# A change to a kernel

A Trainium2 kernel in raw Bass. Each change is traced through the code before it is run; then its result is given, and at the end why.

## The inputs

From the reference program:

~~~python
D_MODEL = 1024
BATCH = 1
SEQ = 256
DEPTH = 2
N_META = 16
HEAD_DIM = 64
N_Q_HEADS = 8
N_KV_HEADS = 2
GROUP = N_Q_HEADS // N_KV_HEADS
ATTN_WIDTH = N_Q_HEADS * HEAD_DIM
KV_WIDTH = N_KV_HEADS * HEAD_DIM
WINDOW = 128
BLOCK = 128
CONV_CH = D_MODEL // 2
CONV_WIDTH = 31
N_BUCKETS = 32
MAX_DISTANCE = 128
D_FF = 2816
N_EXPERTS = 8
TOP_K = 2
D_EXPERT = 1408
N_DENSE = (DEPTH + 1) // 2
N_MOE = DEPTH // 2
ALPHA = (2 * DEPTH) ** 0.25
BETA = (8 * DEPTH) ** -0.25
LN_EPS = 1e-5
Q_END = ATTN_WIDTH
K_END = Q_END + KV_WIDTH
V_END = K_END + KV_WIDTH
GLU_END = V_END + 2 * CONV_CH
GA_END = GLU_END + D_MODEL
GC_END = GA_END + D_MODEL
IN_WIDTH = GC_END
GRID_W = 64
CTX_LEN = 256
N_MIXERS = 2
N_HEADS = 16
HEAD_DIM_2 = D_MODEL // N_HEADS
NA_KH = 8
NA_KW = 16
NA_QCB = NA_KW
NA_KCB = 2 * NA_KW
WA_KV_HEADS = 4
WA_GROUPS = N_HEADS // WA_KV_HEADS
WA_WINDOW = 128
WA_BLOCK = 128
FFN_RES = 0.5
ROPE_BASE = 10000.0
N_MOD = 9
ALPHA_2 = (2 * DEPTH) ** 0.25
NEG_INF = -1e30
def setup_inputs(seed=0):
    out = dict(first_inputs(seed))
    for name, value in second_inputs(seed + 1).items():
        if name != "x":
            out[name + "_2"] = value
    return out
def setup_inputs(seed=0):
    import zlib
    import numpy as np
    out = dict(_drawn_inputs(seed))
    spreads = {}
    factors = {'conv_b': 4.659,
     'conv_ln_g': 14.112,
     'conv_ln_b': 26.286,
     'sinks': 23.664,
     'ctx_2': 121.39,
     'b_mod_2': 7.934,
     'na_rpb_2': 64.0,
     'wa_sinks_2': 143.894,
     'rel_bias': 2.817,
     'c_ctx_2': 3.21}
    for name, (base, spread) in spreads.items():
        noise = np.random.default_rng([zlib.crc32(name.encode()), seed]).standard_normal(out[name].shape)
        drawn = base * np.exp(spread * noise) if base else spread * noise
        out[name] = __import__('jax').numpy.asarray(drawn.astype(out[name].dtype))
    for name, factor in factors.items():
        out[name] = (out[name] * factor).astype(out[name].dtype)
    return out
~~~

## The kernel

This version passes the check below. Parts that the changes do not touch are left out, as marked.

~~~python
import math
from contextlib import ExitStack, nullcontext
import numpy as np
import concourse.bass as bass
import concourse.mybir as mybir
F32 = mybir.dt.float32
F32R = mybir.dt.float32r
U32 = mybir.dt.uint32
ACT = mybir.ActivationFunctionType
ALU = mybir.AluOpType
AX_X = mybir.AxisListType.X
P = 128
D = 1024
KC = D // P
NMETA, SEQ, CTX = 16, 256, 256
# ... lines 16 to 23 left out
D_EXP = 1408
KH = D_EXP // P
DOWN_CUT = 6
N_EXP = 8
CONVC = 512
KCV = CONVC // P
TAPS = 31
# ... lines 31 to 43 left out
BANK_SETS = 4
LAT, CTXT, BOTH = (NMETA, SEQ), (L1, CTX), (NMETA, T2)
FIRST_UPS = 8
W_STEP = 2048
WIN_TILES = [3, 4, 5, 6, 0, 1, 2] + list(range(7, 15))
# ... lines 49 to 56 stand in the diff
C_ID, C_PERM, C_COS, C_SIN = 0, 128, 256, 512
C_NAM, C_WAM, C_IOTA, C_END = 768, 832, 1344, 1352
# ... lines 59 to 64 left out
V_DW = V_CB + 8
V_BM = V_DW + 2 * KCV * TAPS
V_END = V_BM + 144
# ... lines 68 to 101 left out
class Phase:
    def __init__(self, name, prev, kinds, cols, steps=None):
        self.name, self.prev, self.next, self.kinds, self.cols, self.steps = name, prev, None, kinds, cols, steps
# ... lines 105 to 109 left out
        self.p0, self.pieces = self.piece(0, 0), PIECES * self.n
# ... lines 111 to 116 left out
    def bank(self, s):
        if self.name.startswith("win") and s >= GATES_FROM:
# ... lines 119 to 124 stand in the diff
        return self.d0 + d if kind == "d" else self.a0 + len(self.kinds[:s]) - d
    def loads(self, s):
# ... lines 127 to 144 left out
def expert_steps(first):
    first_ups = FIRST_UPS
    steps = [("u", 0, k, r) for r in first for k in range(first_ups)]
# ... lines 148 to 157 left out
def plan():
    ph = {}
    prev = None
    def add(name, kinds, cols=None, steps=None):
# ... lines 162 to 170 left out
            add_steps("ffn", "d", whole_experts(2, (0, L1)))
        else:
            add_steps("moe", "d", whole_experts(N_EXP, LAT))
    eight = list(range(8))
    add_steps("fa0", "d", expert_steps([CTXT, LAT]))
    add_steps("naqkv", "a", linear_steps(eight * 2 + list(range(8, 12)), [LAT] * 8 + [CTXT] * 8 + [BOTH] * 4))
    add_steps("wo0", "d", linear_steps(list(range(4)) * 2, [LAT] * 4 + [CTXT] * 4))
    add_steps("fb0", "d", expert_steps([LAT, CTXT]))
# ... lines 179 to 186 left out
        self.name, self.half, self.source, self.host, self.first = name, half, ph[source], ph[host], first
# ... lines 188 to 192 left out
        self.layer, self.idx = {"b1": (0, 0), "2a0": (0, 3), "2n0": (0, 6), "2b0": (1, 0), "2a1": (1, 3)}[name]
        self.table = ["2a0", "2n0", "2b0", "2a1", "b1"].index(name)
        self.gcol = {"2a0": V_B, "2n0": V_B + 16, "2b0": V_B + 32, "2a1": V_B + 48, "b1": V_LN2 + 16}[name]
    def base(self, c=0):
# ... lines 197 to 209 left out
    last = {n: ph[n].n - KH - KC for n in ("fa0", "fb0", "fa1")}
# ... lines 211 to 215 left out
class Tally:
    def __init__(self, sem):
        self.sem, self.n, self.off = sem, 0, 0
    def inc(self, ins, by=1):
        self.n += by
        ins.then_inc(self.sem, by)
        return ins
    @property
    def value(self):
        return self.n + self.off
def build(nc, ins, out):
    ph = plan()
    halves = half_norms(ph)
    def hosted(p, s):
        for hn in halves:
# ... lines 231 to 234 left out
    with ctx:
# ... lines 236 to 244 left out
        ULF = sb("UL", [P, KC * TALL], F32R)
# ... lines 246 to 252 stand in the diff
        VEC = sb("VEC", [P, V_END])
        MOD = sb("MOD", [P, 2, MOD_STEPS, 2])
        RT = sb("RT", [P, KC, N_EXP])
        CC = sb("CC", [P, KC, 2])
        SCF = sb("SCF", [P, KC, 2])
# ... lines 258 to 264 left out
        NM = sb("NM", [P, 8])
        NMX = sb("NMX", [P, 8])
        DEN = sb("DEN", [P, 8])
# ... lines 268 to 277 left out
        AB = sb("AB", [P, 5, 2, 2, KC])
        GA = sb("GA", [P, 5, 2 * KC])
        with ExitStack() as region:
            HIDH = sb("HIDH", [P, KH, T2], F32R, region)
            HIDL = sb("HIDL", [P, KH, T2], F32R, region)
            SILHT = sb("SILHT", [P, 4, T2], where=region)
# ... lines 284 to 290 stand in the diff
            QKV = sb("QKV", [P, 24, T2], where=region)
# ... lines 292 to 312 left out
        PSA = ctx.enter_context(nc.psum_tensor("PS", [P, 8, 512], F32))
        PS = [PSA[:, b, :] for b in range(8)]
# ... lines 315 to 317 left out
        mod_rows = nc.dram_tensor("mod_rows", (4, 2, MOD_STEPS, 256), F32, kind="Internal").ap()
        na_bias = nc.dram_tensor("na_bias", (8, 2, 64, 2, 2, SEQ), F32, kind="Internal").ap()
        IDENT = CST[:, C_ID:C_ID + P]
# ... lines 321 to 327 left out
        s_pc = sem("s_pc")
        s_mr = [sem(f"s_mr{b}") for b in range(2)]
        s_mrl = sem("s_mrl")
        s_mw = [sem(f"s_mw{b}") for b in range(2)]
        s_mpc = sem("s_mpc")
        s_mev = sem("s_mev")
        s_mrt = sem("s_mrt")
        s_eva = sem("s_eva")
        s_evd = sem("s_evd")
        s_ms = sem("s_ms")
        s_uh = sem("s_uh")
        s_ul = sem("s_ul")
# ... lines 340 to 351 left out
        s_dve = sem("s_dve")
# ... lines 353 to 372 left out
        s_b1 = sem("s_b1")
# ... lines 374 to 385 left out
        s_mod = sem("s_mod")
# ... lines 387 to 389 left out
        s_tab = sem("s_tab")
# ... lines 391 to 402 left out
        U_BEFORE = ["win0", "ffn", "win1", "moe", "fa0", "fa0.1", "naqkv", "naqkv.1", "fb0", "fb0.1", "fa1", "fa1.1",
                    "waqkv", "waqkv.1", "fb1"]
        U_IDX = {n: k for k, n in enumerate(U_BEFORE)}
        for hn in halves:
# ... lines 407 to 412 left out
        LN_BASE, base = {}, 0
# ... lines 414 to 419 left out
        SIL_BASE, base = {}, 0
# ... lines 421 to 423 left out
        HID_BASE, base = {}, 0
# ... lines 425 to 471 left out
        def slot_units(a, t):
            it, r = divmod(t, 4)
            half, r = divmod(r, 2)
            own = ([1, 0] if r == 0 else [2]) if len(a.qts) == 3 else [r]
            units = []
            for x, qt in enumerate(own):
                k0, nk = a.keys[qt]
                at = (0, 0) if x == 0 else (SEQ, 3 * P)
                tiles = [j for j, (c, n) in enumerate(a.vt) if c + n <= nk]
# ... lines 481 to 490 left out
        def vec(col, n=1):
            return VEC[:, col:col + n]
        def mod(layer, idx, c, s):
            t = layer * 72 + idx * KC + c
            return MOD[:, s, t // 2, t % 2:t % 2 + 1]
        STREAM = [(NMETA, SEQ), (L1, CTX)]
        def pair_banks(p, s):
            b, n = p.bank(s), p.steps[s][3][1] if p.steps else SEQ
# ... lines 499 to 510 stand in the diff
            return lambda k: uh[:, k, at:at + n], lambda k: ul[:, k, at:at + n]
        def hid_cols(r):
            at = max(r[0] - NMETA, 0)
            return slice(at, at + r[1])
        def expert_step(s):
            return divmod(s, KH + KC)
        def up_number(p, s):
            return sum(t == "u" for t, _, _, _ in p.steps[:s])
        def hid_made(p, s):
            _, e, _, r = p.steps[s]
# ... lines 521 to 525 left out
        def _(sp):
            def load(p, s, src):
                if p.first + s >= RAW_SLOTS:
                    sp.wait_ge(s_lo, p.raw_user(s))
                sp.dma_start(RAW[:, p.raw(s), 0:p.cols[s]], src).then_inc(s_raw[p.raw(s)], 16)
            def straight(name, w, k0=0):
# ... lines 532 to 544 stand in the diff
                    pieces = [(0, 0, NMETA)] + ([(1, NMETA, nk - NMETA)] if q else [])
                    for v, k0, n in pieces:
                        src = bass.AP(tensor=bias_rows.tensor, offset=v * BW + L1 - q0 + k0,
                                      ap=[[2 * BW - 1, nq], [2 * P * BW, 8], [1, n]])
                        sp.dma_start(B1[q][0:nq, :, k0:k0 + n], src).then_inc(s_b1, 16)
            for i in range(DEPTH):
                if i == 0:
                    sp.dma_start(H[:, :, 0:L1], ins["tokens"]).then_inc(s_x, 16)
# ... lines 553 to 561 left out
                    in_steps("ffn", 0)
                else:
                    in_steps("moe", 2)
# ... lines 565 to 587 left out
                    in_steps("fb0", 2 + N_EXP + 2)
# ... lines 589 to 594 left out
        def _(pool):
# ... lines 596 to 603 left out
            def window_bias():
                pool.dma_start(rpb_rows, ins["na_rpb"].to_broadcast([64, RPB_LEN])).then_inc(s_rpb, 16)
# ... lines 606 to 613 left out
            def bias_row_copies(layer):
                if layer == 0:
                    pool.wait_ge(s_brow, 4)
                    pool.dma_start(bias_row.rearrange("h a w -> h (a w)"), BROW[:, :]).then_inc(s_browd, 16)
                    pool.wait_ge(s_browd, 16)
                    pool.dma_start(bias_rows, bias_row.to_broadcast([8, P, 2 * BW])).then_inc(s_browd, 16)
            for i in range(DEPTH):
                if i == 1:
                    pool.wait_ge(s_pc, ph["win1"].p0)
                pool.memset(HPAD[:, :, 0:TAPS - 1], 0.0).then_inc(s_ms, 1)
                pool.wait_ge(s_ms, 4 + i)
                for half in range(2):
                    other = 1 - half
                    pool.memset(KZ[other * HD:other * HD + HD, half, :], 0.0).then_inc(s_zero, 1)
                    pool.wait_ge(s_zero, 4 * i + 2 * half + 1)
                    pool.memset(VZ[:, half, :].rearrange("p (j d) -> p j d", d=P)[:, :, other * HD:other * HD + HD], 0.0)\
                        .then_inc(s_zero, 1)
# ... lines 631 to 642 stand in the diff
                    if c >= 4:
                        pool.wait_ge(s_ul, KC * U_IDX[name] + c - 3)
                    for st, (t0, nt) in enumerate(STREAM):
                        if t0 < NMETA + n:
# ... lines 647 to 663 stand in the diff
                        sh = MOD[:, st, t:t + KC // 2, :].rearrange("p a b -> p (a b)")
                        pool.tensor_tensor(AB[:, hn.table, st, 1, :], AB[:, hn.table, st, 1, :], sh, ALU.add)
                    pool.tensor_scalar(GA[:, hn.table, :], vec(hn.gcol, 2 * KC), ALPHA, None, ALU.mult).then_inc(s_tab, 1)
            def half_sums(hn):
                s1, s2, cols = TMP[:, 0, hn.t], TMP[:, 1, hn.t], slice(hn.c0, hn.c0 + SEQ)
                per = KC - 1
                pool.wait_ge(s_evd, hn.chunk_ready(1))
                pool.tensor_tensor(s1, H[:, 0, cols], H[:, 1, cols], ALU.add).then_inc(s_s1p, 1)
                for c in range(2, KC):
                    pool.wait_ge(s_evd, hn.chunk_ready(c))
                    pool.wait_ge(s_s1p, per * hn.q + c - 1)
                    pool.tensor_tensor(s1, s1, H[:, c, cols], ALU.add).then_inc(s_s1p, 1)
# ... lines 676 to 682 left out
            def half_residual(hn):
                pool.wait_ge(s_rstd, hn.q + 1)
                for c in range(KC):
                    x = H[:, c, hn.c0:hn.c0 + SEQ]
                    pool.wait_ge(s_hva, hn.base(c + 1))
                    pool.tensor_tensor(x, x, RSTD[:, hn.t], ALU.mult).then_inc(s_hz, 1)
                    pool.wait_ge(s_hz, hn.base(c + 1))
                    pool.tensor_scalar(x, x, GA[:, hn.table, c:c + 1], GA[:, hn.table, KC + c:KC + c + 1],
                                       ALU.mult, ALU.add).then_inc(s_hnew, 1)
            def two_halves(name):
                both = [hn for hn in halves if hn.name == name]
                for hn in both:
                    half_sums(hn)
# ... lines 696 to 703 stand in the diff
                pool.tensor_scalar(TMP[:, c % 4, 0:CTX], H[:, c, L1:TALL], mod(0, 1, c, 1), mod(0, 0, c, 1),
                                   ALU.mult, ALU.add).then_inc(s_um, 1)
            for c in range(KC):
                x = H[:, c, L1:TALL]
                pool.tensor_scalar(x, x, ALPHA, None, ALU.mult).then_inc(s_hnew, 1)
            pool.wait_ge(s_ul, KC * (U_IDX["fa0"] + 1))
            two_halves("b1")
            two_halves("2a0")
            a = atts["na"]
            mask = CST[:, C_NAM:C_NAM + 64].rearrange("p (a k) -> p a k", a=1).to_broadcast([P, 16, 64])
            for it in range(a.inner):
# ... lines 715 to 722 stand in the diff
            def piece_product(p, s, h, groups, arrives=None):
# ... lines 724 to 728 left out
                for g, x in order:
# ... lines 730 to 735 left out
                    halves = [(0, n)] if n < T2 else [(0, SEQ), (SEQ, T2)]
# ... lines 737 to 747 left out
            def all_evacuated(p):
                if p.a0:
                    pe.wait_ge(s_eva, p.a0)
                if p.d0:
                    pe.wait_ge(s_evd, p.d0)
            def pair_step(p, s, xh, xl, made=None, beside=None):
                begin(p, s)
                for h in range(PIECES):
                    groups = []
                    for j in range(2):
                        if p.steps:
                            ps, shared = pair_banks(p, s)[j], p.steps[s][3][1] == SEQ
                        else:
                            ps, shared = PS[p.bank(s) + j][:, 0:xh(0).shape[1]], False
                        groups.append((ps, [(x * 256 + j * P, xh(4 * h + x), xl(4 * h + x)) for x in range(4)],
                                       h == 0 and not (shared and j), h == 1 and not (shared and j == 0)))
# ... lines 764 to 792 stand in the diff
                    for t in range(2):
                        for k in range(KC):
                            last = pe.matmul(PS[5][:, 8 * t:8 * t + 8], H[:, k, NMETA + t * P:NMETA + (t + 1) * P],
                                             RT[:, k, :], start=(k == 0), stop=(k == KC - 1))
                    last.then_inc(s_rt, 1)
                elif s in (5, 7):
                    pe.wait_ge(s_gate, 2 + s // 6)
                    pe.wait_ge(s_cb, 2 * (s // 6))
                    for b in range(2):
                        for t in range(2):
                            for e in range(2):
                                last = pe.matmul(PS[5 + 2 * b][:, e * SEQ + t * P:e * SEQ + (t + 1) * P],
                                                 CBB[b][:, t, e, :], IDENT, start=True, stop=True)
                    last.then_inc(s_cbp, 1)
# ... lines 807 to 822 left out
            def in_steps(name):
                p = ph[name]
                seen = []
                for s, (t, e, k, (c0, n)) in enumerate(p.steps):
                    if t == "u":
                        u = None
                        if name != "wo0" and (c0, n) not in seen and len(seen) < 2:
                            u = s_ul, KC * U_IDX[name + (".1" if seen else "")]
                            seen.append((c0, n))
                            if (c0, n) == BOTH:
                                seen.append(None)
                        pair_step(p, s, *inputs(p, (c0, n)), u)
                    else:
# ... lines 836 to 838 left out
                        for h, ks in enumerate((range(DOWN_CUT), range(DOWN_CUT, KH))):
# ... lines 840 to 849 stand in the diff
                    if name == "waqkv" and s in ROPE_STEPS:
# ... lines 851 to 860 left out
            def norm(name, src, ones, c0, n, sm, there, between=None):
                b0, cs = LN_BASE[name], (KCV if name.startswith("cv") else KC)
# ... lines 863 to 1014 left out
            for i in range(DEPTH):
# ... lines 1016 to 1027 left out
                for s in range(p.n):
                    if s >= 2:
                        pe.wait_ge(s_evd, p.evacs("d", s - 1))
                    for b in range(2):
                        groups = [(PS[4 * (s % 2) + 2 * m + b][:, 0:n],
                                   [(k * 256 + m * P, UH1[:, 4 * b + k, c0:c0 + n], UL1[:, 4 * b + k, c0:c0 + n])
                                    for k in range(KCV)], True, True) for m in range(2)]
                        there = (s_mixl, (KCV + KC) * i) if b else (s_atl, atts[f"b{i}"].it0)
# ... lines 1036 to 1046 stand in the diff
            pe.wait_ge(s_eva, ph["naqkv"].evacs("a"))
            attention("na")
            pe.wait_ge(s_atl, atts["na"].it0 + 8)
            in_steps("wo0")
            in_steps("fb0")
            in_steps("fa1")
            in_steps("waqkv")
            pe.wait_ge(s_eva, ph["waqkv"].evacs("a"))
# ... lines 1055 to 1062 left out
        def _(act):
# ... lines 1064 to 1087 left out
            def norm(name, src, dst, gcol, c0, n, func=ACT.Identity, u=None, between=None, beside=None):
                b0, cs = LN_BASE[name], (KCV if name.startswith("cv") else KC)
# ... lines 1090 to 1103 left out
                for c in range(cs + lag):
                    if c < cs:
                        act.wait_ge(s_nrm, b0 + c + 1)
                        act.activation(dst[:, c, c0:c0 + n], src[:, c, c0:c0 + n], func,
                                       bias=vec(gcol + cs + c), scale=vec(gcol + c)).then_inc(s_ln, 1)
                    if c >= lag and make:
                        make(c - lag)
            def plain_u(name, c0, n, ln):
                def make(c):
                    act.wait_ge(s_ln, LN_BASE[ln] + c + 1)
                    act.activation(UH2[:, c, 0:n] if name == "moe" else UH1[:, c, c0:c0 + n], H[:, c, c0:c0 + n], ACT.Copy).then_inc(s_uh, 1)
                return 1, make
            def modulated_u(name, c0, n):
                def make(c):
                    act.wait_ge(s_um, UM_IDX[name] * KC + c + 1)
                    act.activation(UH2[:, c, 0:n], TMP[:, c % 4, 0:n], ACT.Copy).then_inc(s_uh, 1)
                return 2, make
            def scale_h(name, c0, n):
                act.wait_ge(s_ul, KC * (U_IDX[name] + 1))
# ... lines 1123 to 1146 stand in the diff
            def half_norm(hn, j):
                cols = slice(hn.c0, hn.c0 + SEQ)
                for c in range(*hn.squares.get(j, (0, 0))):
                    act.wait_ge(s_ctr, hn.base(c + 1))
                    if c >= 4:
# ... lines 1152 to 1157 stand in the diff
                for c in range(*hn.make.get(j, (0, 0))[0:2]):
                    act.wait_ge(s_hva, hn.base(c + 1))
                    act.activation(UH2[:, c, hn.t], TMP[:, 2 + c % 2, hn.t], ACT.Identity,
                                   bias=AB[:, hn.table, hn.half, 1, c:c + 1]).then_inc(s_uh, 1)
            def routing(s):
                if s == 2:
                    scale_h("moe", NMETA, SEQ)
                elif s == 3:
                    act.wait_ge(s_gate, 1)
                    act.activation(GT[:, :, 1:2], GT[:, :, 0:1], ACT.Exp).then_inc(s_gexp, 1)
                elif s in (6, 8):
                    act.wait_ge(s_cbp, 1 + s // 8)
                    for b in range(2):
                        e = 4 * (s // 8) + 2 * b
                        act.activation(CB[:, e:e + 2, :].rearrange("p a t -> p (a t)"), PS[5 + 2 * b][:, :],
                                       ACT.Copy).then_inc(s_cb, 1)
            def in_steps(name, copies=None):
                p = ph[name]
                for s, (t, _, k, (c0, n)) in enumerate(p.steps):
                    if copies:
# ... lines 1178 to 1181 left out
                        act.activation(dsts[1], pair_banks(p, s)[1], ACT.Copy, scale=scale).then_inc(s_eva, 1)
                        ahead(p, s, (1,))
                    elif t == "u" and name != "wo0":
# ... lines 1185 to 1190 left out
                        ahead(p, s, (1,))
                        act.wait_ge(s_evd, p.evacs("d", s + 1))
# ... lines 1193 to 1202 stand in the diff
            def qkv_copies(name):
                queries = 4
                def copies(s):
                    _, _, k, (c0, n) = ph[name].steps[s]
                    r = slice(c0 - NMETA, c0 - NMETA + n)
                    return (QKV[:, 2 * k, r], QKV[:, 2 * k + 1, r]), SCALE if k < queries else 1.0
                return copies
            def copy_step(p, s, dsts, n, scale=1.0):
# ... lines 1211 to 1213 left out
                act.activation(dsts[1], PS[p.bank(s) + 1][:, 0:n], ACT.Copy, scale=scale).then_inc(s_eva, 1)
                ahead(p, s, (1,))
            def first_attention(i):
# ... lines 1217 to 1225 left out
                def exps(t):
                    act.wait_ge(s_sb, a.unit0 + t + 1)
                    for b, it, half, qt, nk, _, at, _ in slot_units(a, t):
                        nq = a.qts[qt][1]
                        act.activation(SB1[0:nq, t % 4, at:at + nk], PS[4 + t % 2][0:nq, at:at + nk], ACT.Exp,
                                       bias=NM[0:nq, b:b + 1], accum_out=DEN[0:nq, b:b + 1])
                        last = act.activation(ESK[0:nq, b:b + 1], SK1[0:nq, a.layer, 2 * it + half:2 * it + half + 1], ACT.Exp,
                                              bias=NM[0:nq, b:b + 1])
# ... lines 1234 to 1316 left out
            for i in range(DEPTH):
# ... lines 1318 to 1371 left out
                for s in range(4):
                    ahead(p, s)
                    for m in range(2):
                        act.wait_ge(s_mix, KC * i + 2 * s + m + 1)
                        act.activation(MIXH[:, 2 * s + m, c0:c0 + n], TMP[:, 2 + m, 0:n], ACT.Copy).then_inc(s_mixh, 1)
# ... lines 1377 to 1379 left out
                nm = "moe" if i else "ffn"
                norm(f"a{i}", H, H, V_LN1 + 16 * i, c0, n, u=plain_u(nm, c0, n, f"a{i}"))
                if i == 0:
                    scale_h(nm, c0, n)
# ... lines 1384 to 1392 stand in the diff
            in_steps("fa1")
# ... lines 1394 to 1402 left out
        def _(dve):
            own = Tally(s_dve)
            def link(ins):
                own.inc(ins)
                dve.wait_ge(s_dve, own.value)
# ... lines 1408 to 1417 left out
            def norm(name, src, c0, n, u=None, between=None, beside=None):
                b0, cs = LN_BASE[name], (KCV if name.startswith("cv") else KC)
# ... lines 1420 to 1429 left out
                for c in range(cs + lag):
                    if c < cs:
                        x = src[:, c, c0:c0 + n]
                        dve.tensor_tensor(x, x, RSTD[:, 0:n], ALU.mult).then_inc(s_nrm, 1)
# ... lines 1434 to 1437 left out
            def low_u(name, c0, n):
                modulated = name in UM_IDX
                def make(c):
                    dve.wait_ge(s_uh, KC * U_IDX[name] + c + 1)
                    full = TMP[:, c % 4, 0:n] if modulated else H[:, c, c0:c0 + n]
                    uh, ul = (UH2[:, c, 0:n], UL2[:, c, 0:n]) if name in ("moe", "fb1") else (UH1[:, c, c0:c0 + n], UL1[:, c, c0:c0 + n])
# ... lines 1444 to 1476 stand in the diff
                                      ALU.subtract).then_inc(s_ul, 1)
# ... lines 1478 to 1483 stand in the diff
                        dve.tensor_tensor(x, x, PS[5][:, 0:SEQ], ALU.subtract).then_inc(s_ctr, 1)
# ... lines 1485 to 1488 left out
                v, v1, u, u1 = hn.make.get(j, (0, 0, 0, 0))
                while v < v1 or u < u1:
                    if v < v1 and v < u + 2:
                        if v >= 2:
                            dve.wait_ge(s_ul, hn.u + v - 1)
                        dve.scalar_tensor_tensor(TMP[:, 2 + v % 2, hn.t], H[:, v, cols], AB[:, hn.table, hn.half, 0, v:v + 1],
                                                 RSTD[:, hn.t], ALU.mult, ALU.mult).then_inc(s_hva, 1)
# ... lines 1496 to 1511 left out
            def routing(s):
                if s == 2:
                    dve.wait_ge(s_rt, 1)
                    link(dve.tensor_copy(LG[:, :, :].rearrange("p a e -> p (a e)"), PS[5][:, 0:16]))
                    for t in range(2):
                        link(dve.max(MX8[:, t, :], LG[:, t, :]))
                        link(dve.max_index(IX8[:, t, :], MX8[:, t, :], LG[:, t, :]))
                    link(dve.tensor_copy(IXF[:, :, :], IX8[:, :, :]))
                    dve.tensor_tensor(GT[:, :, 0:1], MX8[:, :, 1:2], MX8[:, :, 0:1], ALU.subtract).then_inc(s_gate, 1)
                elif s == 4:
                    dve.wait_ge(s_gexp, 1)
                    link(dve.tensor_scalar(GT[:, :, 2:3], GT[:, :, 1:2], 1.0, None, ALU.add))
                    link(dve.reciprocal(GT[:, :, 2:3], GT[:, :, 2:3]))
                    link(dve.tensor_tensor(GT[:, :, 3:4], GT[:, :, 1:2], GT[:, :, 2:3], ALU.mult))
                    for t in range(2):
                        for r, oh in enumerate((OH1, OH2)):
                            link(dve.tensor_scalar(oh[:, t, :], CST[:, C_IOTA:C_IOTA + 8], IXF[:, t, r:r + 1],
                                                   GT[:, t, 2 + r:3 + r], ALU.is_equal, ALU.mult))
                    link(dve.tensor_tensor(OH1[:, :, :], OH1[:, :, :], OH2[:, :, :], ALU.add))
                    for b in range(2):
                        last = weight_rows(b, 2 * b)
                    last.then_inc(s_gate, 1)
                elif s == 6:
                    dve.wait_ge(s_cbp, 1)
                    for b in range(2):
                        last = weight_rows(b, 4 + 2 * b)
                    last.then_inc(s_gate, 1)
                elif s == KH - 1:
                    dve.wait_ge(s_cb, 4)
            def in_steps(name, gate=None, residuals=None):
                p = ph[name]
                for s, (t, e, k, (c0, n)) in enumerate(p.steps):
# ... lines 1544 to 1558 left out
                    else:
# ... lines 1560 to 1562 left out
                        else:
# ... lines 1564 to 1570 left out
                            if name == "moe":
                                link(dve.tensor_tensor(HT[:, k % 2, 0:n], ps[:, 0:n], CB[:, e, :], ALU.mult))
                                dve.tensor_tensor(x, x, HT[:, k % 2, 0:n], ALU.add).then_inc(s_evd, 1)
                            elif name == "ffn":
                                dve.tensor_tensor(x, x, ps[:, 0:n], ALU.add).then_inc(s_evd, 1)
                            else:
# ... lines 1577 to 1586 stand in the diff
                            ahead(p, s, (1,))
            def first_attention(i):
                a = atts[f"b{i}"]
                def normalised(t):
                    dve.wait_ge(s_ex, a.unit0 + t + 1)
                    units = [(u[0], a.qts[u[3]][1], u[4], u[6]) for u in slot_units(a, t)]
                    for b, nq, _, _ in units:
                        own.inc(dve.tensor_tensor(DEN[0:nq, b:b + 1], DEN[0:nq, b:b + 1], ESK[0:nq, b:b + 1], ALU.add))
                    dve.wait_ge(s_dve, own.value)
# ... lines 1596 to 1623 left out
            def attention(name):
# ... lines 1625 to 1627 left out
                def biased(g):
                    it, qt = divmod(g, n)
                    _, nk, _ = seen_by(a, qt)
# ... lines 1631 to 1708 left out
            for i in range(DEPTH):
# ... lines 1710 to 1766 left out
                for s in range(4):
                    ahead(p, s, (0,))
                    multiplied(dve, p, s)
                    for j in range(2):
                        x = H[:, 2 * s + j, c0:c0 + n]
                        last = dve.scalar_tensor_tensor(x, x, ALPHA, PS[p.bank(s) + j][:, 0:n], ALU.mult, ALU.add)
                    last.then_inc(s_evd, 1)
                    ahead(p, s, (1,))
                nm = "moe" if i else "ffn"
                norm(f"a{i}", H, c0, n, low_u(nm, c0, n))
                in_steps(nm)
                dve.wait_ge(s_evd, ph[nm].evacs("d"))
# ... lines 1779 to 1786 stand in the diff
                ahead(p, s)
# ... lines 1788 to 1790 left out
            attention("na")
# ... lines 1792 to 1797 stand in the diff
                ahead(p, s)
# ... lines 1799 to 1820 left out
def _linear(w, order=None):
# ... lines 1822 to 1842 left out
    order = [hcols, np.arange(512, 768)]
    for t in range(KCV):
        order += [768 + t * P + np.arange(P), 768 + CONVC + t * P + np.arange(P)]
    order = np.concatenate(order + [np.arange(768 + 2 * CONVC, 768 + 2 * CONVC + 2 * D)])
# ... lines 1847 to 1897 left out
    ins = {k: nc.dram_tensor(f"in_{k}", a.shape, F32, kind="ExternalInput").ap() for k, a in arrays.items()}
# ... lines 1899 to 1903 left out
~~~

## The check

Each version is built for the chip and then run in the instruction-level simulator with its race detector on. The run must end, and the outputs must be finite and agree with the reference within bounds. A version can fail by a data race, a semaphore race, a deadlock, NaN or inf, wrong values, a read of memory that it has not written, or a refusal by the build. The simulator fills memory that was never written with NaN and refuses most reads of bytes that still belong to an earlier tile.

## Change 1, to the kernel above

~~~diff
--- before.py
+++ after.py
@@ -49,8 +49,10 @@
 CONV_FROM, CONV_TAPS = 4, 3
 KEPT_BUSY = ("emb", "a0", "b0", "a1", "2n1")
 MOD_STEPS = 2 * 9 * D // 256
-MOD_EXPERTS = 6
-MOD_PER_EXPERT = MOD_STEPS // MOD_EXPERTS
+MOD_LAYER = MOD_STEPS // 2
+MOD_FROM = {"ffn": 1, "fa0": 22}
+MOD_LOAD_LAG = 4
+MLD_STEP, TURN_STEP = {"moe": 19, "fb0": 19}, {"moe": 22, "fb0": 22}
 BW = 400
 RPB_R, RPB_C = 15, 31
 RPB_LEN = 16 * RPB_R * RPB_C
@@ -119,6 +121,8 @@
             return 2 * (s % 2)
         if self.name.startswith("wout"):
             return 2 * (s % BANK_SETS)
+        if self.name == "ffn":
+            return 2 * (s % (BANK_SETS - 1))
         return 2 * ((self.first + s) % BANK_SETS)
     def evacs(self, kind, s=None):
         d = self.kinds[:s].count("d")
@@ -246,7 +250,6 @@
         UH1, UL1 = [t[:, U_AT:U_AT + KC * U_ROW].rearrange("p (k t) -> p k t", k=KC) for t in (UHF, ULF)]
         UH2, UL2 = [t[:, U_AT:U_AT + KC * T2].rearrange("p (k t) -> p k t", k=KC) for t in (UHF, ULF)]
         TMP = sb("TMP", [P, 4, T2])
-        MLD = TMP[0:MOD_STEPS, :, :].rearrange("p a (b n) -> p (a b) n", b=2)
         STD = sb("STD", [P, T2])
         RSTD = sb("RSTD", [P, T2])
         CST = sb("CST", [P, C_END])
@@ -284,7 +287,8 @@
             CB = sb("CB", [P, N_EXP, SEQ], where=region)
             MROW = sb("MROW", [P, 2, 256], where=region)
             MRAW = sb("MRAW", [P, W_STEP], where=region)
-        MTILE = [MRAW[:, :], TMP[:, :, :].rearrange("p a b -> p (a b)")]
+        MTILE = [MRAW[:, :], CB[:, :, :].rearrange("p a b -> p (a b)")]
+        MLD = MRAW[0:MOD_LAYER, :].rearrange("p (b n) -> p b n", b=8)
         SIL, HT = SILHT[:, 0:2, :], SILHT[:, 2:4, :]
         CBB = [t[:, :].rearrange("p (t e c) -> p t e c", t=2, e=2) for t in (STD, RSTD)]
         with ExitStack() as region:
@@ -499,12 +503,23 @@
             return [PS[b][:, 0:n], PS[b][:, n:2 * n] if n == SEQ else PS[b + 1][:, 0:n]]
         def streams_of(r):
             return [(st, t0, nt) for st, (t0, nt) in enumerate(STREAM) if r[0] <= t0 < r[0] + r[1]]
-        def mod_tiles(s):
-            return (2 * (s // 3), 2 * (s // 3) + 1) if s % 3 == 1 and s < 18 else ()
+        def mod_steps(name):
+            steps = [(s, t, k, r) for s, (t, _, k, r) in enumerate(ph[name].steps) if s >= MOD_FROM[name]]
+            if name == "fa0":
+                steps = [x for x in steps if x[1] == "u" or x[3] == BOTH or x[2] not in (1, 3, 5)]
+            return [x[0] for x in steps[:MOD_LAYER]]
+        TABS = [9, 15]
+        MOD_AT = {name: mod_steps(name) for name in MOD_FROM}
+        def mod_tile(name, s):
+            if name in MOD_AT and s in MOD_AT[name]:
+                return MOD_LAYER * (name == "fa0") + MOD_AT[name].index(s)
+            return None
+        def mod_bank(k):
+            return PS[6 + k % 2] if k < MOD_LAYER else PS[1 + 2 * (k % 2)]
         def norm_banks(name):
             return (PS[3], PS[1]) if name.startswith("cv") else (PS[1], PS[3])
-        def mod_rows_of(g, st, j):
-            return PS[1 + 4 * (g // 2) + 2 * j][:, (2 * (g % 2) + st) * MOD_STEPS:(2 * (g % 2) + st + 1) * MOD_STEPS]
+        def mod_rows_of(st, j):
+            return PS[1][:, (2 * st + j) * MOD_LAYER:(2 * st + j + 1) * MOD_LAYER]
         def inputs(p, r):
             c0, n = r
             uh, ul, at = (UH1, UL1, c0) if p.name == "ffn" else (UH2, UL2, c0 - NMETA)
@@ -532,13 +547,30 @@
                 p = ph[name]
                 for s in range(p.n):
                     load(p, s, w[k0 + s])
+            def mod_load(k):
+                if k == 0:
+                    sp.wait_ge(s_pc, ph["ffn"].p0)
+                if k == MOD_LAYER:
+                    sp.wait_ge(s_mrt, 1)
+                    sp.wait_ge(s_evd, ph["moe"].evacs("d", ph["moe"].n))
+                sp.wait_ge(s_mpc, k + 1)
+                sp.dma_start(MTILE[k % 2], ins["w_mod"][k]).then_inc(s_mw[k % 2], 16)
             def in_steps(name, e0):
                 p = ph[name]
                 for s, (t, e, k, _) in enumerate(p.steps):
                     load(p, s, ins["w_gu" if t == "u" else "w_dn"][e0 + e, k])
+                    tile = mod_tile(name, s - MOD_LOAD_LAG)
+                    if tile is not None:
+                        mod_load(tile)
+                for s in range(p.n - MOD_LOAD_LAG, p.n):
+                    if mod_tile(name, s) is not None:
+                        mod_load(mod_tile(name, s))
             def bias_tiles(layer):
                 if layer == 0:
                     sp.wait_ge(s_browd, 32)
+                else:
+                    for b in range(2):
+                        sp.wait_ge(s_mr[b], MOD_LAYER // 2 * 64 + 16)
                 sp.wait_ge(s_pc, ph[f"win{layer}"].p0)
                 for q, (q0, nq) in enumerate(((0, NMETA), (NMETA, P), (NMETA + P, P))):
                     nk = q0 + nq
@@ -631,12 +663,6 @@
                     pool.wait_ge(s_zero, 4 * i + 2 * half + 2)
                 bias_row_copies(i)
             window_bias()
-            pool.wait_ge(s_pc, ph["moe"].p0)
-            pool.wait_ge(s_ul, KC * (U_IDX["moe"] + 1))
-            with pool.Fori(0, MOD_EXPERTS) as i:
-                for k in range(MOD_PER_EXPERT):
-                    pool.wait_ge(s_mpc, i * MOD_PER_EXPERT + k + 1)
-                    pool.dma_start(MTILE[k % 2], ins["w_mod"][i * MOD_PER_EXPERT + k]).then_inc(s_mw[k % 2], 16)
             def modulate(name, ln, layer, idx, n):
                 for c in range(KC):
                     pool.wait_ge(s_ln, LN_BASE[ln] + c + 1)
@@ -647,17 +673,16 @@
                             last = pool.tensor_scalar(TMP[:, c % 4, t0 - NMETA:t0 - NMETA + nt], H[:, c, t0:t0 + nt],
                                                       mod(layer, idx + 1, c, st), mod(layer, idx, c, st), ALU.mult, ALU.add)
                     last.then_inc(s_um, 1)
-            def tables():
-                named = [hn for hn in halves if hn.half == 0]
+            def tables(layer):
+                named = [hn for hn in halves if hn.half == 0 and hn.layer == layer]
                 for hn in named:
                     t = (hn.layer * 72 + hn.idx * KC) // 2
                     for st in range(2):
-                        sh = MOD[:, st, t:t + KC // 2, :].rearrange("p a b -> p (a b)")
                         up = MOD[:, st, t + KC // 2:t + KC, :].rearrange("p a b -> p (a b)")
                         pool.tensor_tensor(AB[:, hn.table, st, 0, :], vec(hn.gcol, KC), up, ALU.mult)
                         pool.tensor_tensor(AB[:, hn.table, st, 1, :], vec(hn.gcol + KC, KC), up, ALU.mult)\
                             .then_inc(s_tab, 1)
-                pool.wait_ge(s_tab, 10)
+                pool.wait_ge(s_tab, TABS[layer] - len(named))
                 for hn in named:
                     t = (hn.layer * 72 + hn.idx * KC) // 2
                     for st in range(2):
@@ -696,8 +721,8 @@
                 for hn in both:
                     if name != "2a1" or hn.half == 0:
                         half_residual(hn)
-            pool.wait_ge(s_mod, 10)
-            tables()
+            pool.wait_ge(s_mod, 5)
+            tables(0)
             for c in range(KC):
                 if c >= 4:
                     pool.wait_ge(s_ul, KC * U_IDX["fa0"] + c - 3)
@@ -715,8 +740,11 @@
                 pool.wait_ge(s_nbd[it % 2], 16 * (it // 2 + 1))
                 nbv = window_bias_of(it).rearrange("p a (r k) -> p (a r) k", k=64)
                 pool.tensor_tensor(nbv, nbv, mask, ALU.add).then_inc(s_nb, 1)
-            for name in ("2n0", "2b0", "2a1"):
-                two_halves(name)
+            two_halves("2n0")
+            pool.wait_ge(s_mod, 10)
+            tables(1)
+            two_halves("2b0")
+            two_halves("2a1")
             modulate("fb1", "2n1", 1, 6, SEQ)
         @block.tensor
         def _(pe):
@@ -764,29 +792,28 @@
                     piece_product(p, s, h, groups, made and (made[0], [made[1] + 4 * h + x + 1 for x in range(4)]))
                     if beside:
                         beside(h)
-            def mod_product(i, k):
-                pe.wait_ge(s_mev, i * MOD_PER_EXPERT + k + 1)
-                pe.wait_ge(s_mw[k % 2], (i * (MOD_PER_EXPERT // 2) + k // 2 + 1) * 16)
+            def mod_product(k):
+                pe.wait_ge(s_mev, k + 1)
+                pe.wait_ge(s_mw[k % 2], (k // 2 + 1) * 16)
                 for b in range(2):
                     for g in range(4):
-                        last = pe.matmul(PS[1 + 2 * (k % 2)][32 * g:32 * g + 2, 0:256], SCF[:, 4 * b + g, :],
+                        last = pe.matmul(mod_bank(k)[32 * g:32 * g + 2, 0:256], SCF[:, 4 * b + g, :],
                                          MTILE[k % 2][:, (4 * b + g) * 256:(4 * b + g + 1) * 256], start=b == 0, stop=b == 1)
                 last.then_inc(s_mpc, 1)
-            def mod_turn():
-                pe.wait_ge(s_mrl, 16)
-                pe.wait_ge(s_mev, MOD_STEPS + 2)
-                for j in range(2):
-                    for g in range(4):
-                        for st in range(2):
-                            last = pe.transpose(mod_rows_of(g, st, j), MLD[:, 2 * g + st, j * P:(j + 1) * P],
-                                                IDENT[0:MOD_STEPS, 0:MOD_STEPS])
+            def mod_turn(layer):
+                pe.wait_ge(s_mrl, 16 * (layer + 1))
+                for g in range(4):
+                    for st in range(2):
+                        for j in range(2):
+                            last = pe.matmul(mod_rows_of(st, j), MLD[:, 2 * g + st, j * P:(j + 1) * P],
+                                             IDENT[0:MOD_LAYER, 0:MOD_LAYER], start=g == st == j == 0,
+                                             stop=g == 3 and st == j == 1)
                 last.then_inc(s_mrt, 1)
-            def beside_moe(i, s):
-                if i < MOD_EXPERTS:
-                    for k in mod_tiles(s):
-                        mod_product(i, k)
-                elif i == MOD_EXPERTS and s == 3:
-                    mod_turn()
+            def mods(name, s):
+                if mod_tile(name, s) is not None:
+                    mod_product(mod_tile(name, s))
+                if TURN_STEP.get(name) == s:
+                    mod_turn(int(name == "fb0"))
             def routing(s):
                 if s == 1:
                     pe.wait_ge(s_ln, LN_BASE["a1"] + KC)
@@ -840,10 +867,9 @@
                             terms = [((x - ks[0]) * P, HIDH[:, x, r], HIDL[:, x, r]) for x in ks]
                             part = made and (made[0], made[1][ks[0]:ks[-1] + 1])
                             piece_product(p, s, h, [(PS[p.bank(s)][:, 0:n], terms, h == 0, h == 1)], part)
-                    if name == "moe":
-                        if s < KH:
-                            routing(s)
-                        beside_moe(*expert_step(s))
+                    if name == "moe" and s < KH:
+                        routing(s)
+                    mods(name, s)
                     hn, j = hosted(p, s)
                     if hn:
                         half_sum(hn, j)
@@ -1036,11 +1062,12 @@
                         piece_product(p, s, b, groups, (there[0], [there[1] + k + 1 for k in range(KCV)]) if s == 0 else None)
                 straight(f"wout{i}", c0, n, (s_mixl, (KCV + KC) * i + KCV), MIXH, MIXL)
                 norm(f"a{i}", H, ONES, c0, n, s_evd, lambda c: ph[f"wout{i}"].evacs("d", c // 2 + 1))
-                if i == 1:
+                if i == 0:
                     pe.wait_ge(s_silc, 1)
                 nm = "moe" if i else "ffn"
                 in_steps(nm)
                 if i == 0:
+                    pe.wait_ge(s_mev, MOD_LAYER + 2)
                     norm("b0", H, ONES, c0, n, s_evd, lambda c: ph[nm].evacs("d") - KC + c + 1)
             in_steps("fa0")
             in_steps("naqkv")
@@ -1123,24 +1150,26 @@
                 if name == "moe":
                     act.wait_ge(s_rt, 1)
                 act.mul(H[:, :, c0:c0 + n], H[:, :, c0:c0 + n], ALPHA).then_inc(s_hs, 1)
-            def mod_out(i, k):
-                act.wait_ge(s_mpc, i * MOD_PER_EXPERT + k + 3)
-                act.wait_ge(s_mr[k % 2], (i * (MOD_PER_EXPERT // 2) + k // 2) * 64 + 16)
-                act.activation(MROW[:, k % 2, :], PS[1 + 2 * (k % 2)][:, 0:256], ACT.Copy).then_inc(s_mev, 1)
-                act.wait_ge(s_mev, i * MOD_PER_EXPERT + k + 3)
+            def mod_out(k):
+                act.wait_ge(s_mpc, k + 3)
+                act.wait_ge(s_mr[k % 2], (k // 2) * 64 + 16)
+                act.activation(MROW[:, k % 2, :], mod_bank(k)[:, 0:256], ACT.Copy).then_inc(s_mev, 1)
+                act.wait_ge(s_mev, k + 3)
                 for g in range(4):
-                    act.dma_start(mod_rows[g, :, i * MOD_PER_EXPERT + k, :], MROW[32 * g:32 * g + 2, k % 2, :])\
-                        .then_inc(s_mr[k % 2], 16)
-            def beside_moe(i, s):
-                if i < MOD_EXPERTS:
-                    for k in mod_tiles(s - 1) if s else ():
-                        mod_out(i, k)
-                elif i == MOD_EXPERTS:
-                    if s == 0:
-                        for b in range(2):
-                            act.wait_ge(s_mr[b], MOD_STEPS // 2 * 64 + 16)
-                        act.dma_start(MLD[:, :, :], mod_rows.rearrange("g r t n -> t (g r) n")).then_inc(s_mrl, 16)
-                elif 1 <= s <= KC:
+                    act.dma_start(mod_rows[g, :, k, :], MROW[32 * g:32 * g + 2, k % 2, :]).then_inc(s_mr[k % 2], 16)
+            def rows_kept(layer):
+                for b in range(2):
+                    act.wait_ge(s_mr[b], (layer + 1) * MOD_LAYER // 2 * 64 + 16)
+            def mods(name, s):
+                if mod_tile(name, s - 1) is not None:
+                    mod_out(mod_tile(name, s - 1))
+                if MLD_STEP.get(name) == s:
+                    layer = int(name == "fb0")
+                    rows_kept(layer)
+                    act.dma_start(MLD[:, :, :], mod_rows[:, :, layer * MOD_LAYER:(layer + 1) * MOD_LAYER, :]
+                                  .rearrange("g r t n -> t (g r) n")).then_inc(s_mrl, 16)
+            def context_input(s):
+                if 1 <= s <= KC:
                     c = s - 1
                     act.wait_ge(s_um, UM_IDX["fa0"] * KC + c + 1)
                     act.activation(UH2[:, c, SEQ:T2], TMP[:, c % 4, 0:CTX], ACT.Copy).then_inc(s_uh, 1)
@@ -1152,6 +1181,8 @@
                         act.wait_ge(s_s2p, (KC - 1) * hn.q + max(c - 4, 1))
                     slot, at = hn.square(c)
                     act.activation(TMP[:, slot, at], H[:, c, cols], ACT.Square).then_inc(s_hsq, 1)
+                if j == 0:
+                    act.wait_ge(s_tab, TABS[hn.layer])
                 if j == hn.rstd:
                     act.wait_ge(s_hv, hn.q + 1)
                     act.activation(STD[:, hn.t], PS[7][:, 0:SEQ], ACT.Sqrt, bias=EPST[:, 0:1]).then_inc(s_hstd, 1)
@@ -1193,10 +1224,11 @@
                         act.activation(HIDH[:, k, hid_cols((c0, n))], HT[:, k % 2, 0:n], ACT.Copy).then_inc(s_hid, 1)
                     else:
                         ahead(p, s)
-                    if name == "moe":
-                        if s < KH:
-                            routing(s)
-                        beside_moe(*expert_step(s))
+                    if name == "moe" and s < KH:
+                        routing(s)
+                    mods(name, s)
+                    if name == "moe" and expert_step(s)[0] == N_EXP - 1:
+                        context_input(expert_step(s)[1])
                     hn, j = hosted(p, s)
                     if hn:
                         half_norm(hn, j)
@@ -1384,9 +1416,10 @@
                 in_steps(nm)
                 if i == 0:
                     norm("b0", H, H, V_LN2, c0, n, u=plain_u("win1", 0, L1, "b0"))
-            act.wait_ge(s_tab, 15)
+            act.wait_ge(s_tab, TABS[0])
             in_steps("fa0")
             in_steps("naqkv", qkv_copies("naqkv"))
+            rows_kept(1)
             attention("na")
             in_steps("wo0")
             in_steps("fb0")
@@ -1444,33 +1477,23 @@
                     dve.tensor_tensor(ul, full, uh.bitcast(F32),
                                       ALU.subtract).then_inc(s_ul, 1)
                 return (3 if modulated else 2), make
-            def mod_round(g):
-                if g == 0:
-                    dve.wait_ge(s_mrt, 1)
-                else:
-                    dve.wait_ge(s_dve, mod_rounds[-1])
+            def mod_sum(layer):
+                dve.wait_ge(s_mrt, layer + 1)
+                tiles = slice(layer * MOD_LAYER, (layer + 1) * MOD_LAYER)
+                bias = VEC[:, V_BM + layer * 2 * MOD_LAYER:V_BM + (layer + 1) * 2 * MOD_LAYER].rearrange("p (t j) -> p t j", j=2)
                 for st in range(2):
-                    for j in range(2):
-                        base = MOD[:, st, :, j] if g else VEC[:, V_BM + j:V_BM + 2 * MOD_STEPS:2]
-                        own.inc(dve.tensor_tensor(MOD[:, st, :, j], mod_rows_of(g, st, j), base, ALU.add))
-                mod_rounds.append(own.value)
-            def mod_finish():
-                dve.wait_ge(s_dve, mod_rounds[-1])
-                for l in range(2):
-                    for idx in (1, 4, 7, 2, 8):
-                        m = MOD[:, :, l * 36 + idx * 4:l * 36 + idx * 4 + 4, :]
-                        dve.tensor_scalar(m, m, *((1.0, None, ALU.add) if idx in (1, 4, 7) else (0.5, None, ALU.mult)))\
-                            .then_inc(s_mod, 1)
-            mod_rounds = []
-            def beside_moe(i, s):
-                if i < MOD_EXPERTS:
-                    return
-                if i == MOD_EXPERTS:
-                    if 4 <= s < 8:
-                        mod_round(s - 4)
-                    elif s == 8:
-                        mod_finish()
-                elif 2 <= s <= KC + 1:
+                    rows = PS[1][:, 2 * st * MOD_LAYER:2 * (st + 1) * MOD_LAYER].rearrange("p (j t) -> p t j", j=2)
+                    last = dve.tensor_tensor(MOD[:, st, tiles, :], rows, bias, ALU.add)
+                link(last)
+                for idx in (1, 4, 7, 2, 8):
+                    m = MOD[:, :, layer * 36 + idx * 4:layer * 36 + idx * 4 + 4, :]
+                    dve.tensor_scalar(m, m, *((1.0, None, ALU.add) if idx in (1, 4, 7) else (0.5, None, ALU.mult)))\
+                        .then_inc(s_mod, 1)
+            def mods(name, s):
+                if TURN_STEP.get(name) == s - 1:
+                    mod_sum(int(name == "fb0"))
+            def context_input(s):
+                if 2 <= s <= KC + 1:
                     c = s - 2
                     dve.wait_ge(s_uh, KC * U_IDX["fa0"] + c + 1)
                     dve.tensor_tensor(UL2[:, c, SEQ:T2], TMP[:, c % 4, 0:CTX], UH2[:, c, SEQ:T2].bitcast(F32),
@@ -1478,6 +1501,7 @@
             def half_norm(hn, j):
                 cols = slice(hn.c0, hn.c0 + SEQ)
                 if j in hn.centre:
+                    dve.wait_ge(s_tab, TABS[hn.layer])
                     dve.wait_ge(s_hm, hn.q + 1)
                     for c in range(*hn.centre[j]):
                         x = H[:, c, cols]
@@ -1577,10 +1601,11 @@
                                 gated_range(ps, k, (c0, n), gate).then_inc(s_evd, 1)
                         if j < KC - 1:
                             ahead(p, s, (1,))
-                    if name == "moe":
-                        if s < KH:
-                            routing(s)
-                        beside_moe(e, s % (KH + KC))
+                    if name == "moe" and s < KH:
+                        routing(s)
+                    mods(name, s)
+                    if name == "moe" and e == N_EXP - 1:
+                        context_input(s % (KH + KC))
                     if hn:
                         half_norm(hn, j)
                         if j == KC - 1 and (t == "d" or name == "wo0"):
@@ -1779,8 +1804,7 @@
                 if i == 0:
                     norm("b0", H, c0, n, low_u("win1", 0, L1))
                 else:
-                    dve.wait_ge(s_mod, 10)
-            dve.wait_ge(s_tab, 15)
+                    dve.wait_ge(s_mod, 5)
             in_steps("fa0", (0, 2), 2)
             p = ph["naqkv"]
             for s in range(p.n):
@@ -1792,6 +1816,7 @@
             dve.wait_ge(s_hnew, KC * 4)
             in_steps("wo0", (0, 5), 4)
             in_steps("fb0", (0, 8), 6)
+            dve.wait_ge(s_mod, 10)
             in_steps("fa1", (1, 2), 8)
             p = ph["waqkv"]
             for s in range(p.n):
~~~

### Trace

1. Hunks in order.
 - Constants: 72 tiles become two layers of 36, hosted in `ffn` from step 1 and `fa0` from step 22; `MLD` and turn steps 19 and 22 in `moe` and `fb0`.
 - `bank`: `ffn` uses three sets, banks 0-5.
 - `MLD` moves from `TMP` to `MRAW[0:36]`; `MTILE[1]` moves from `TMP` to `CB`.
 - `mod_steps`, `mod_tile`, `mod_bank`, `TABS` are new; `mod_rows_of` shrinks to `PS[1]`.
 - SP: `mod_load`, lag 4; `bias_tiles(1)` waits `s_mr`.
 - Pool: the `Fori` of loads goes; `tables` is split by layer.
 - PE: `mod_product(k)`, `mod_turn(layer)`, an `s_mev` wait before norm b0, `s_silc` wait at i == 0.
 - ACT: `mod_out`, `rows_kept`, `MLD` DMA, `context_input`, `s_tab` waits.
 - DVE: `mod_sum`, `context_input`, `s_tab` and `s_mod` waits.

2. Tile count. `ffn` has 2 × (11+8) = 38 steps. Steps 1..37 cut to 36 gives 1..36, so tile k sits at step k+1, and ACT's `mod_out(35)` falls in step 37, which exists. For `fa0` the end of `expert_steps` is left out. `last = ph[n].n - KH - KC` fits 27 steps (16 split ups, 3 wide ups, 8 wide downs) and then 19 per range, 65 in all. From 22 that is 43, less 6 excluded downs, 37, cut to 36. On that reading the last tile is at step 63 and its `mod_out` at 64. Index 71 is reached.

3. Semaphore counts. `s_mev`, `s_mpc` and `s_mr` carry starting values 2, 2, 16, as the old formulas used. Product 0 needs `s_mev` 1. Product 17 needs 18 = 2 + 16 outs, so out 15 has left bank 7. Load k needs `s_mpc` k+1, so product k-2 has read that tile. `s_mw` for k=71 is 36·16; old and new agree. Out k needs `s_mr` (k//2)·64+16. `rows_kept(0)` is 18·64+16 and `rows_kept(1)` 36·64+16, both exact. Where the starting increments and `s_silc` are issued is left out; if they sat late, `ffn` would hang. Not visible.

4. Can SP and PE lock? `mod_load(k)` comes after the weights of step k+5 and waits for product k-2, at step k-1. PE step k+1 needs tile k, thus SP past weights k+5. With five or more RAW slots the freed user is step k or earlier. `RAW_SLOTS` is left out. The tail loop, steps 34..37, issues the tiles of 34, 35, 36. No cycle in the printed lines.

5. PSUM in `ffn`. Products use PS[6], PS[7]; steps use 0..5, a wide up taking b and b+1. `wout0` step 3 used 6 and 7, and norm a0 waits for its evacuation. `mod_out` copies all 128 partitions though only rows 32g..32g+1 are written: `PS[bank+j][:, 0:n]` with n=272 in `wout0` has filled columns 0:256, so no unwritten word is read. The three-set rotation relies on `begin`, left out; win's `2 * (s % 2)` already departs from four sets, so a fixed distance of four is unlikely.

6. PSUM in `fa0`. Tiles 36.. use PS[1], PS[3]. Wide ups 16..18 held odd banks; their sets are re-entered by steps 20..22, whose begin needs their evacuation. Product 36 follows step 22's pieces. Later steps are downs (even bank) or n=256 ups, where both outputs share `PS[b]`. Half norms sit in 5 and 7. `naqkv` wide steps come 16 steps later, after ACT passed the last `mod_out`. Clear.

7. `mod_turn`. Sixteen matmuls write four 36-column groups of PS[1], `start` only on the first, `stop` only on the last. By the Trainium skill's PSUM page `first_mm` clears the whole bank's bits for the quadrants written; output is 128 partitions, so every other group's g=0 matmul overwrites and g=1..3 accumulate. The result sums over g, as the old four rounds did. Shapes: MLD [36,128], IDENT [36,36], out [128,36]. Columns (2·st+j)·36, read as `(j t) -> t j`; bias `(t j)` from V_BM+72·layer matches the old stride-2 slices. In `moe` odd bank 1 is idle (routing uses 5 and 7). In `fb0` step 22 is a down and ups after it are split, so PS[1] stays free until `waqkv`.

8. `mod_sum` reads one PSUM and one SBUF tensor, legal on VectorE. The second add carries `link`; DVE is in-order, so the first is finished too before the in-place scalings. `s_mod` reaches 5, then 10.

9. `MRAW` and `CB` lifetimes. The first load waits `s_pc` for `ffn.p0`, past all `wout0` pieces. `MLD` in `moe` step 19: no tile is in flight, and `rows_kept(0)` covers the DRAM rows. Load 36 waits `s_mrt` 1 (turn has read MRAW) and every `moe` evacuation (CB reads). The rearrange `t (g r) n` keeps g and r mergeable: 2·72·256 against 72·256. Second `MLD`, `fb0` step 19, follows product 70 by far.

10. MROW and aliasing buffers. After `ffn`, the last out's DMAs may still read MROW while win1 begins. `bias_tiles(1)` waits for `s_mr`. Pool's HPAD, KZ and VZ memsets wait only for `s_pc`; whether any lies over MROW is left out. Similarly after `fa0`: QKV is 49152 bytes, under HIDH+HIDL+SILHT (53248), so the `naqkv` copies miss MROW, assuming both regions start together; `rows_kept(1)` precedes `attention("na")`. Who loads the window bias tiles, and where, is not shown.

11. Tables. Layer 0 holds b1, 2a0, 2n0: 3 × 3 = 9 increments, inner wait 9-3 = 6 = 3 × 2. Layer 1: 15-2 = 13 = 9+4. Exact. The removed `sh` in the first loop was unused there. Does waiting for `s_mod` 10 after `two_halves("2n0")` block anyone? DVE gives it at `fb0` step 23; 2n0 feeds the first 16 `fb0` steps, so it is finished by Pool independently. 2b0 is used only after. ACT waits for `s_tab` 15 at j==0 of 2b0, DVE at its centring. No cycle.

12. Pool now begins the context modulation near `moe` step 23, writing TMP. The old `MLD` there is gone; norm a1's TMP reads precede the `moe` ups. Chunks 4..7 wait for `s_ul`, given in expert 7. No wait for the context load is printed. `fa0` and `fb0` gates read layer 0 after `s_mod` 5; `fa1` waits for 10, while `mod_sum(1)` writes only tiles 36..71.

13. Weighing. No printed line shows a fault; counts, banks and layouts close. The riskiest access is MROW's last row DMAs against the attention buffers laid over it, closed by `sp.wait_ge(s_mr[b], MOD_LAYER // 2 * 64 + 16)` and `rows_kept(1)` as far as shown. If it does fail, a data race there is likeliest, then a hang from slots or starting values. The forecast is a pass.

Verdict before the run: it passes the check (chance of passing: 75 in 100).

### Result

The version passed the check. It also gave the right result on a Trainium2 chip.

## Why change 1 passed

A near version failed with a data race:

~~~text
RaceCondition: Single-core race (core 0)
WRITE(B1_2) without proper synchronization with prior op READ(MROW) that updates s_mr0 to 1120, but this WRITE only waited on s_mr0 >= 1104. Both are SDMA packets (numbered per (queue, engine) ring, over the whole run, in the order their producers registered them): prior is packets on HWDGE queue of Activation (qActDynamicHW) engines 0,1 (#146 on engine 0); current is packets on HWDGE queue of SP (qSPDynamicHW) engines 0,1,2,3,4,5,6,7,8,9,10,11,12,13,14,15 (#80 on engine 0): different DMA queues, and nothing but a waited semaphore orders packets across queues. Remedy: wait the earlier DMA's se [cut]
[cut]
~~~

From that version to this one:

~~~diff
--- before.py
+++ after.py
@@ -549,4 +549,6 @@
                     load(p, s, w[k0 + s])
             def mod_load(k):
+                if k == 0:
+                    sp.wait_ge(s_pc, ph["ffn"].p0)
                 if k == MOD_LAYER:
                     sp.wait_ge(s_mrt, 1)
@@ -558,15 +560,16 @@
                 for s, (t, e, k, _) in enumerate(p.steps):
                     load(p, s, ins["w_gu" if t == "u" else "w_dn"][e0 + e, k])
-                    tile = mod_tile(name, s - MOD_LOAD_LAG) if name == "fa0" else None
+                    tile = mod_tile(name, s - MOD_LOAD_LAG)
                     if tile is not None:
                         mod_load(tile)
-                if name == "fa0":
-                    for s in range(p.n - MOD_LOAD_LAG, p.n):
-                        tile = mod_tile(name, s)
-                        if tile is not None:
-                            mod_load(tile)
+                for s in range(p.n - MOD_LOAD_LAG, p.n):
+                    if mod_tile(name, s) is not None:
+                        mod_load(mod_tile(name, s))
             def bias_tiles(layer):
                 if layer == 0:
                     sp.wait_ge(s_browd, 32)
+                else:
+                    for b in range(2):
+                        sp.wait_ge(s_mr[b], MOD_LAYER // 2 * 64 + 16)
                 sp.wait_ge(s_pc, ph[f"win{layer}"].p0)
                 for q, (q0, nq) in enumerate(((0, NMETA), (NMETA, P), (NMETA + P, P))):
@@ -647,12 +650,6 @@
                     pool.wait_ge(s_browd, 16)
                     pool.dma_start(bias_rows, bias_row.to_broadcast([8, P, 2 * BW])).then_inc(s_browd, 16)
-            def mod_loads():
-                pool.wait_ge(s_pc, ph["ffn"].p0)
-                for k in range(MOD_LAYER):
-                    pool.wait_ge(s_mpc, k + 1)
-                    pool.dma_start(MTILE[k % 2], ins["w_mod"][k]).then_inc(s_mw[k % 2], 16)
             for i in range(DEPTH):
                 if i == 1:
-                    mod_loads()
                     pool.wait_ge(s_pc, ph["win1"].p0)
                 pool.memset(HPAD[:, :, 0:TAPS - 1], 0.0).then_inc(s_ms, 1)
~~~

The weak place is `MROW`, whose row DMAs can outlive `ffn`. `mod_out(k)` ends in four `act.dma_start(mod_rows[g, :, k, :], ...)` reads of `MROW`. ACT itself waits for them only when that half of `MROW` is used again, or in `rows_kept`. After `ffn`, SP loads the window-bias tiles `B1`, and the message shows that `B1_2` lies over `MROW`.

In the near version `bias_tiles(1)` waited only for `s_pc`. The named read takes `s_mr0` to 1120 = 16 + 17·64 + 16, the first row DMA of tile 34. The order that SP had reached only 1104 = 17·64 + 16, which is the value `mod_out(34)` waits for before it writes `MROW`. Tile 34's own reads were therefore uncovered.

This version adds `sp.wait_ge(s_mr[b], MOD_LAYER // 2 * 64 + 16)` for both semaphores. That is 1168, the full count after all 18 tiles of each parity, and it stands before the first `B1` DMA of layer 1.

The deciding rule comes from the message: "nothing but a waited semaphore orders packets across queues". The Trainium skill's DMA page agrees that only the full completion count shows that a DMA has finished.

The trace in hindsight. Step 10 decided it, and step 13 named the `MROW` row DMAs and the `s_mr` wait that closes them. One remark in step 7 goes too far: that PS[1] stays free until `waqkv`. `U_BEFORE` lists `fa1.1`, so `fa1` also has two ranges, and if it is built like `fa0` in step 2, its wide ups take odd banks before `waqkv`. This does no harm, since `mod_sum(1)` reads PS[1] at step 23 of `fb0`. The value 1120 confirms step 3's starting 16 for `s_mr0`. The pass settles, for the simulator, the doubts left open over `s_silc` and the starting counts, `RAW_SLOTS`, and Pool's memsets beside `MROW`. Steps 2, 3, 4, 5, 10 and 12 rested partly on left-out lines. Step 10 did not identify the overlaid buffer, whose layout is not printed; the near version's message names it as `B1_2`.

To carry over. When a change moves staged row DMAs to an earlier phase, check that every later writer of memory over the staging buffer is ordered after the DMAs' full final count, by its own wait or through another engine's, not merely after the end of the compute phase.
